# A change to a kernel

A Trainium2 kernel in raw Bass. Each change is traced through the code before it is run; then its result is given, and at the end why.

## The inputs

From the reference program:

~~~python
D_MODEL = 2048
BATCH = 1
SEQ = 512
DEPTH = 1
DEC_BATCH = 8
DEC_SEQ = 1
PAST_LEN = 4096
PAGE_SIZE = 128
MIX_WIDTH = D_MODEL
W_LRU = MIX_WIDTH // 2
LRU_HEADS = 8
LRU_HD = W_LRU // LRU_HEADS
CONV_W = 4
LRU_C = 8.0
W_POOL = MIX_WIDTH - W_LRU
POOL_WINDOWS = (2, 4, 8, 16)
POOL_GROUPS = len(POOL_WINDOWS)
POOL_GD = W_POOL // POOL_GROUPS
POOL_BUF = max(POOL_WINDOWS) - 1
D_FF = 4 * D_MODEL
EPS = 1e-6
kernel_name = "hymba_rglru_pool_decode_step"
_drawn_inputs = setup_inputs
def setup_inputs(seed: int = 0) -> dict:
    key = jax.random.key(seed)
    ks = jax.random.split(key, 24)
    f32 = jnp.float32
    nrm = lambda k, s, sc: jax.random.normal(k, s, f32) * sc
    a0 = jax.random.uniform(ks[10], (DEPTH, W_LRU), f32, 0.9, 0.999)
    base = a0 ** (1.0 / LRU_C)
    lru_lambda = jnp.log(base) - jnp.log1p(-base)
    return {
        "x_prompt": nrm(ks[0], (BATCH, SEQ, D_MODEL), 1.0),
        "x_sample": nrm(ks[1], (DEC_BATCH, DEC_SEQ, D_MODEL), 1.0),
        "state_lru_h": nrm(ks[2], (DEPTH, DEC_BATCH, W_LRU), 0.5),
        "state_conv": nrm(ks[3], (DEPTH, DEC_BATCH, CONV_W - 1, W_LRU), 1.0),
        "state_pool": nrm(ks[4], (DEPTH, DEC_BATCH, POOL_BUF, W_POOL), 1.0),
        "norm_mix_g": 1.0 + nrm(ks[5], (DEPTH, D_MODEL), 0.02),
        "w_in": nrm(ks[6], (DEPTH, D_MODEL, 2 * W_LRU + W_POOL), D_MODEL ** -0.5),
        "conv_w": nrm(ks[7], (DEPTH, CONV_W, W_LRU), CONV_W ** -0.5),
        "conv_b": nrm(ks[8], (DEPTH, W_LRU), 0.01),
        "w_rg_a": nrm(ks[9], (DEPTH, LRU_HEADS, LRU_HD, LRU_HD), LRU_HD ** -0.5),
        "b_rg_a": nrm(ks[11], (DEPTH, W_LRU), 0.01),
        "w_rg_x": nrm(ks[12], (DEPTH, LRU_HEADS, LRU_HD, LRU_HD), LRU_HD ** -0.5),
        "b_rg_x": nrm(ks[13], (DEPTH, W_LRU), 0.01),
        "lru_lambda": lru_lambda,
        "w_pool": nrm(ks[14], (DEPTH, POOL_GROUPS, POOL_GD, POOL_GD), POOL_GD ** -0.5),
        "pool_scale": 0.5 + nrm(ks[15], (DEPTH, W_POOL), 0.05),
        "w_out": nrm(ks[16], (DEPTH, MIX_WIDTH, D_MODEL), MIX_WIDTH ** -0.5),
        "norm_mlp_g": 1.0 + nrm(ks[17], (DEPTH, D_MODEL), 0.02),
        "w_up": nrm(ks[18], (DEPTH, D_MODEL, D_FF), D_MODEL ** -0.5),
        "w_down": nrm(ks[19], (DEPTH, D_FF, D_MODEL), D_FF ** -0.5),
        "norm_final_g": 1.0 + nrm(ks[20], (D_MODEL,), 0.02),
    }
def setup_inputs(seed=0):
    import zlib
    import numpy as np
    out = dict(_drawn_inputs(seed))
    spreads = {}
    factors = {'b_rg_a': 23.486, 'b_rg_x': 8.0, 'norm_mlp_g': 3.25, 'norm_final_g': 8.248}
    for name, (base, spread) in spreads.items():
        noise = np.random.default_rng([zlib.crc32(name.encode()), seed]).standard_normal(out[name].shape)
        drawn = base * np.exp(spread * noise) if base else spread * noise
        out[name] = __import__('jax').numpy.asarray(drawn.astype(out[name].dtype))
    for name, factor in factors.items():
        out[name] = (out[name] * factor).astype(out[name].dtype)
    return out
~~~

## The kernel

This version passes the check below. Parts that the changes do not touch are left out, as marked.

~~~python
from contextlib import ExitStack
import concourse.bass as bass
from concourse import mybir
F32 = mybir.dt.float32
F32R = mybir.dt.float32r
ALU = mybir.AluOpType
ACT = mybir.ActivationFunctionType
AX_X = mybir.AxisListType.X
P = 128
D = 2048
KC = D // P
PROMPT = 512
SAMPLES = 8
TOK = PROMPT + SAMPLES
HALF = TOK // 2
W_LRU = 1024
HEADS = W_LRU // P
CONV_W = 4
WINDOWS = (2, 4, 8, 16)
POOL_BUF = 15
GROUPS = 4
EPS = 1e-6
UNIT = 2 * 256
RING = 4
PAIR_UNITS = 8
IN_PAIRS, OUT_PAIRS = 12, 8
HALF_COLS = PROMPT // 2
FF = 8192
KP = KC // 2
UP_PAIRS = FF // 256
# ... lines 31 to 37 stand in the diff
PRODUCT_BANK = (BANK_A, BANK_B, BANK_A, BANK_C, BANK_B, BANK_D, BANK_C)
WARM = 14 * (512,) + 24 * (128,)
PRODUCT_OPENS = (True, True, False, True, False, True, False)
IN_ORDER, LAST_ORDER = tuple(range(PRODUCTS)), (0, 1, 2, 4, 5, 3, 6)
CUTS = ((0, 6, 12, 18, 24, 28, 32), (0, 6, 12, 18, 22, 26, 32), (0, 2, 8, 14, 20, 26, 32), (0, 2, 8, 14, 20, 26, 32),
        (0, 3, 9, 15, 21, 26, 32), (0, 4, 10, 16, 22, 26, 32), (0, 4, 10, 16, 22, 26, 32), (0, 5, 11, 17, 23, 27, 32))
ROUNDS = 4 * ((2, 3, 4, 5, 6, 7, 0, 1),) + ((2, 3, 4, 5, 6, 1, 7, 0), (7, 6, 2, 3, 0, 4, 5, 1))
SEGMENTS = [(n, CUTS[n][g], CUTS[n][g + 1]) for g, order in enumerate(ROUNDS) for n in order]
FINALS = ROUNDS[-1]
FIRST_FINAL, LAST, LAST_N = len(SEGMENTS) - OUT_PAIRS, len(SEGMENTS) - 1, FINALS[-1]
FIRST_USE, LAST_USE = {}, {}
for _s, (_n, _first, _end) in enumerate(SEGMENTS):
    assert 0 < _end - _first <= WINDOW
    for _kp in range(_first, _end):
        FIRST_USE.setdefault(_kp, _s)
        LAST_USE[_kp] = _s
UP_Q = PRODUCTS * UP_PAIRS
# ... lines 55 to 67 left out
SENT = {}
for _m in range(UP_PAIRS):
    SENT[_m] = SENT.get(_m - 2, 0) + 16 * (3 if in_odd_place(_m) else 2)
# ... lines 71 to 77 stand in the diff
AUX_AT = W_AT + 3 * RING * UNIT * 4
LAST_AT = AUX_AT + 3 * UNIT * 4
ARENA = max(LAST_AT + (1 + SAMPLES + 3 + SAMPLES + POOL_BUF + SAMPLES) * HEADS * 4, AUX_AT + 4 * 2 * 256 * 4)
FORM_SET = FORMS * HALF * 4
PAIR_BYTES = 2 * TOK * 4
STAGE_AT = 6 * 2 * FORM_SET
FREE_Y = 2 * FORM_SET
ROWS_BYTES = KP * 256 * 4
D_ROWS, SHORT_ROWS = WINDOW * 256 * 4, 2 * 256 * 4
D_SLOT = 2 * WINDOW * P * 4
# ... lines 88 to 94 left out
ROWS_OF = {}
# ... lines 96 to 98 left out
    ROWS_OF[_name] = _at
# ... lines 100 to 106 left out
        self.eng, self.sem, self.count, self.shift = eng, sem, 0, 0
# ... lines 108 to 117 left out
        self.shift, self.count = self.saved, self.base + turns * self.per_turn
def build(nc, x_prompt, x_sample, state_lru_h, state_conv, state_pool, norm_mix_g, w_in, conv_w, conv_b,
# ... lines 120 to 122 left out
    with ExitStack() as ctx:
        def sb(name, shape, dt=F32):
            return ctx.enter_context(nc.sbuf_tensor(name, shape, dt))
        def sem(name):
            return ctx.enter_context(nc.semaphore(name))
        sb("arena", [P, ARENA // 4])
        arena_at = nc.sbuf_base - ARENA
        def at_byte(name, offset, shape, dt=F32):
            return nc.alloc_sbuf_tensor_at(name, shape, dt, offset=arena_at + offset)
# ... lines 132 to 139 left out
        aux_raw = at_byte("aux_raw", AUX_AT, [P, UNIT])
# ... lines 141 to 148 left out
        sets = [at_byte(f"forms{o}", o * 2 * FORM_SET, [P, 2, FORMS, HALF], F32R) for o in range(6)]
# ... lines 150 to 158 left out
        slot_at = (Y_LOW_AT + FREE_Y, Y_LOW_AT + FREE_Y + 2 * KP * P * 4, W_AT + 2 * KP * 256 * 4)
        u_high = [at_byte(f"u_high{b}", at, [P, KP, P], F32R) for b, at in enumerate(slot_at)]
        u_low = [at_byte(f"u_low{b}", at + KP * P * 4, [P, KP, P], F32R) for b, at in enumerate(slot_at)]
        parts = at_byte("product_parts", STAGE_AT + 2 * PAIR_BYTES, [P, 4, HALF])
        p1_copy, p5_copy, p57, u2 = (parts[:, n] for n in range(4))
        f_out = [at_byte(f"f_out{b}", STAGE_AT + b * PAIR_BYTES, [P, 4, HALF]) for b in range(2)]
        even_sums = at_byte("even_sums", AUX_AT + KP * P * 4, [P, 3, HALF])
        odd_sums = at_byte("odd_sums", Y_HIGH_AT + FREE_Y + 2 * ROWS_BYTES, [P, 2, HALF])
# ... lines 167 to 173 stand in the diff
        d_even += [at_byte(f"d_even{b}", at, [P, 2, 256]) for b, at in ((2, AUX_AT), (3, AUX_AT + 2 * SHORT_ROWS))]
        d_odd += [at_byte(f"d_odd{b}", at, [P, 2, 256]) for b, at in
                  ((2, AUX_AT + SHORT_ROWS), (3, AUX_AT + 3 * SHORT_ROWS))]
# ... lines 177 to 185 stand in the diff
        ones = sb("ones", [P, P])
        vec = sb("vec", [P, P])
        half_bias = sb("half_bias", [P, 2 * HEADS])
        lru_c = sb("lru_c", [P, 2, HEADS])
        tiny = sb("tiny", [P, 4, HEADS])
        xs_t = sb("xs_t", [P, P])
        xs_rows = sb("xs_rows", [P, P])
# ... lines 193 to 197 left out
        ps = ctx.enter_context(nc.psum_tensor("ps", [P, 8, 512], F32))
        flat = area[:].rearrange("p k t -> p (k t)")
        x_rows = flat[:, 0:4 * D].rearrange("p (t d) -> p t d", t=4)
        STATE_CHUNKS = 3 + SAMPLES
        state_rows = flat[:, 0:STATE_CHUNKS * P].rearrange("p (n f) -> p n f", n=STATE_CHUNKS)
        at = [0]
# ... lines 204 to 213 left out
        at[0] = 0
        pool_in, sum_a, sum_b = work(PEXT), work(PEXT), work(PEXT)
        pooled, head_fix = work(TOK), work(POOL_BUF)
        sample_squares = aux_raw[:].rearrange("p (a t) -> p a t", a=4)
        samples_y, samples_out = xs_rows, xs_t
        x_t_dram = nc.dram_tensor("x_t_spill", (KC, P, PROMPT), F32).ap()
        sums_dram = nc.dram_tensor("sums_spill", (OUT_PAIRS, P, 4, HALF), F32).ap()
# ... lines 221 to 227 stand in the diff
        hi_ready, lo_ready, unit_used = sem("hi_ready"), sem("lo_ready"), sem("unit_used")
# ... lines 229 to 245 left out
                                                       sem("pool_mm"))
# ... lines 247 to 252 stand in the diff
        rows_in = [[sem(f"{which}_rows_in{b}") for b in range(2)] for which in ("even", "odd")]
        t_ready = {r: sem(f"t_ready{r}") for r in (1, 3, 5, 6)}
        u_hi, u_lo, u_used = sem("u_hi"), sem("u_lo"), sem("u_used")
        p1_copied, p5_copied, p57_ready, u2_ready = sem("p1_copied"), sem("p5_copied"), sem("p57_ready"), sem("u2_ready")
        c11_ready, c_ready, f_relu, f_ready = sem("c11_ready"), sem("c_ready"), sem("f_relu"), sem("f_ready")
        f_out_sent = [sem(f"f_out_sent{b}") for b in range(2)]
# ... lines 259 to 267 stand in the diff
        last_added = sem("last_added")
        halves_scaled, half_total, half_mean, half_root, half_rstd = (
            sem("halves_scaled"), sem("half_total"), sem("half_mean"), sem("half_root"), sem("half_rstd"))
        states_stored = sem("states_stored")
# ... lines 272 to 289 left out
        def blocks_at(q):
# ... lines 291 to 293 left out
            else:
                seg = (q - UP_Q) // PRODUCTS
                first, end = SEGMENTS[seg][1:]
# ... lines 297 to 301 left out
        def slot_of(q):
            if q < UP_Q:
                return u_high[q % SLOTS][:], u_low[q % SLOTS][:]
            first, end = SEGMENTS[(q - UP_Q) // PRODUCTS][1:]
            return d_high[q % SLOTS][:, 0:end - first, :], d_low[q % SLOTS][:, 0:end - first, :]
        def halves(v):
            return v.rearrange("p (a t) -> p a t", a=2)
        def column(name, c, step=None):
            return vec[:, bass.ds(ROWS_OF[name] + c, 1)]
        w_in_v = w_in[0].rearrange("(k p) e -> p k e", p=P)
# ... lines 312 to 317 stand in the diff
            return slot if slot < HEADS else HEADS + 2 * pool_group((slot - HEADS) // 2) + slot % 2
        block = ctx.enter_context(nc.Block())
        @block.sync
        def _(sp):
# ... lines 322 to 338 stand in the diff
                    sp.wait_ge(lo_ready, 8 * n + (j - 3))
                    sp.sem_inc(loads, 1)
                sp.dma_start(raw[:, j % RING, :].rearrange("p (k e) -> p k e", k=2), src).then_inc(raw_in[j % RING], 16)
            def load_heads(i):
                sp.dma_start(aux_raw[:, 0:256].rearrange("p (h e) -> p h e", h=2),
                             w_rg_a[0, bass.ds(2 * i, 2)].rearrange("h p e -> p h e")).then_inc(aux_in, 16)
                sp.dma_start(aux_raw[:, 256:512].rearrange("p (h e) -> p h e", h=2),
# ... lines 346 to 348 left out
            def heads_turn(i, first):
                for j in range(RING + 2 if first else 0, PAIR_UNITS):
                    load_x_unit(i, j)
                if first:
                    sp.wait_ge(small_t, 1)
# ... lines 354 to 395 left out
            for seg, (n, first, end) in enumerate(SEGMENTS):
                for i, rows in enumerate((d_even, d_odd)):
# ... lines 398 to 401 left out
                    elif seg == 2:
                        sp.wait_ge(u_used, UP_Q)
                    elif seg == 3:
                        sp.wait_ge(u_lo, first_q(2))
                    else:
                        sp.wait_ge(u_lo, first_q(seg - 2) + (4 if i == 0 else 7))
                    sp.dma_start(rows[rows_set(seg)][:, 0:end - first, :],
                                 w_down_v[:, i, first:end, 256 * n:256 * n + 256]).then_inc(d_rows_in[i][seg % 4], 16)
            for m, (c, t) in enumerate(OUT_TILES):
                sp.wait_ge(y_even if m % 2 == 0 else y_odd, m // 2 + 1)
                sp.dma_start(y_prompt[0, t * P:(t + 1) * P, c * 512:(c + 1) * 512], y_rows[:, m, :]).then_inc(y_stored, 16)
            sp.wait_ge(y_even, 9)
            sp.dma_start(y_sample.rearrange("b s (c f) -> (b s c) f", f=P), samples_out[:]).then_inc(y_stored, 16)
            sp.wait_ge(y_stored, 16 * 17)
        @block.gpsimd
        def _(pool):
            pool.memset(ident[:], 0.0).then_inc(ident_ready, 1)
# ... lines 419 to 426 stand in the diff
                if k == STATE_CHUNKS + 1:
# ... lines 428 to 431 left out
                    pool.dma_start(state_rows[0:96, 1:3, :],
# ... lines 433 to 438 stand in the diff
            for s in spilled:
                pool.wait_ge(s, 16 * 4)
            def load_x2(o):
                pool.dma_start(x2[o % 2][:, :, 0:PROMPT],
                               x_t_dram[2 * o:2 * o + 2].rearrange("k p t -> p k t")).then_inc(x_back[o % 2], 16)
# ... lines 444 to 446 left out
            rows = aux_raw[:].rearrange("p (n f) -> p n f", n=4)
            pool.dma_start(lru_prompt[0, 0, :].rearrange("(c f) -> c f", f=P), rows[0:8, 0, :]).then_inc(states_stored, 16)
            pool.dma_start(lru_sample[0].rearrange("b (c f) -> (b c) f", f=P), rows[8:72, 0, :]).then_inc(states_stored, 16)
            pool.dma_start(conv_prompt[0, 0].rearrange("k (c f) -> (k c) f", f=P), rows[0:24, 1, :]).then_inc(states_stored, 16)
            for b in range(SAMPLES):
                pool.dma_start(conv_sample[0, b, 2, :].rearrange("(c f) -> c f", f=P),
                               rows[24 + 8 * b:32 + 8 * b, 1, :]).then_inc(states_stored, 16)
            pool.dma_start(pool_prompt[0, 0].rearrange("k (c f) -> (k c) f", f=P), rows[0:120, 2, :]).then_inc(states_stored, 16)
            for b in range(SAMPLES):
                pool.dma_start(pool_sample[0, b, POOL_BUF - 1, :].rearrange("(c f) -> c f", f=P),
                               rows[8 * b:8 * b + 8, 3, :]).then_inc(states_stored, 16)
            for o in range(OUT_PAIRS):
                pool.wait_ge(pair_evac, 5 + o)
                pool.dma_start(sums_dram[o], x2[o % 2][:].rearrange("p k (a t) -> p (k a) t", a=2)).then_inc(x2_out[o % 2], 16)
                if o < OUT_PAIRS - 2:
                    pool.wait_ge(blocks_ready, 2 * o + 2)
# ... lines 463 to 485 stand in the diff
                pool.dma_start(parts_dram[m, :, 0], f_high).then_inc(split_sent, 16)
                pool.dma_start(to[:, 0:4, :], f_out[m % 2][:]).then_inc(f_out_sent[m % 2], 16)
                if not in_odd_place(m):
                    pool.dma_start(to[:, 4:FORMS, :], (end_sums if m == UP_PAIRS - 1 else even_sums)[:]).then_inc(f_out_sent[m % 2], 16)
                else:
                    pool.dma_start(to[:, 4:6, :], odd_sums[:]).then_inc(f_out_sent[m % 2], 16)
# ... lines 492 to 510 stand in the diff
                    if SENT_FOR[kp] == seg:
                        load_forms(kp)
# ... lines 513 to 519 stand in the diff
                    pool.wait_ge(u_used, first_q(FIRST_FINAL))
                else:
                    pool.wait_ge(f_out_sent[0], SENT[UP_PAIRS - 2])
                    pool.wait_ge(f_out_sent[1], SENT[UP_PAIRS - 1])
                pool.dma_start(x3[n][:].rearrange("p k (a t) -> p (k a) t", a=2), sums_dram[n]).then_inc(x3_in[i], 16)
            pool.wait_ge(states_stored, 16 * (6 + 2 * SAMPLES))
        @block.tensor
        def _(pe):
            def unit(n, j, buf, high, low):
# ... lines 529 to 531 left out
                for kk in range(2):
                    k = 2 * j + kk
                    first, last = k == 0, k == KC - 1
                    for t in range(2):
                        wh, wl = (w[:, s, kk, t * P:(t + 1) * P] for w in (w_high, w_low))
# ... lines 537 to 542 left out
                        for a in range(2):
                            out = ps[:, 4 * buf + 2 * t + a, 0:HALF]
                            mm = pe.matmul(out, wl, high[:, k, a * HALF:(a + 1) * HALF], start=False, stop=last)
                mm.then_inc(unit_used, 1)
            def split_product(banks, w_col, terms, done):
                for a in range(2):
                    out = ps[:, banks + a, 0:HALF]
                    for m, (slot, col) in enumerate(terms):
                        wh, wl = aux_high[:, col:col + P], aux_low[:, col:col + P]
                        xh = y_high[:, bass.ds(slot, 1), a * HALF:(a + 1) * HALF]
                        xl = y_low[:, bass.ds(slot, 1), a * HALF:(a + 1) * HALF]
                        pe.matmul(out, wh, xh, start=(m == 0), stop=False)
                        pe.matmul(out, wh, xl, start=False, stop=False)
                        mm = pe.matmul(out, wl, xh, start=False, stop=(m == len(terms) - 1))
# ... lines 557 to 568 left out
            def pool_product(n):
# ... lines 570 to 573 left out
                slots = (HEADS + 2 * n, HEADS + 2 * n + 1)
                for t in range(2):
# ... lines 576 to 582 stand in the diff
                for t in range(4):
# ... lines 584 to 595 stand in the diff
            pe.wait_ge(xs_lo, 1)
            for j in range(PAIR_UNITS):
                if 1 <= j < PAIR_UNITS - 1:
                    turn_x(2 * j + 2)
                    turn_x(2 * j + 3)
                if j == PAIR_UNITS - 1:
                    pe.wait_ge(x_staged, KC)
# ... lines 603 to 611 left out
                    for b in range(SAMPLES):
                        mm = pe.transpose(ps[:, 5 + b // 4, 120 * (b % 4):120 * (b % 4) + 120], state_rows[0:120, 3 + b, :],
# ... lines 614 to 661 left out
            for m, (rows, last) in enumerate(((72, lru_last[:]), (88, conv_last[:]), (120, pool_last[:, 0:POOL_BUF, :]),
                                              (64, pool_last[:, POOL_BUF:POOL_BUF + SAMPLES, :]))):
                pe.transpose(ps[0:rows, 4 + m, 0:P], last.rearrange("p j c -> p (j c)"), ident[:]).then_inc(last_t, 1)
# ... lines 665 to 672 left out
            def product(m, r):
                q = PRODUCTS * m + (LAST_ORDER.index(r) if m == ALL_M - 1 else r)
                form, bank_at = PRODUCT_FORM[r], 4 * (m % 2) + PRODUCT_BANK[r]
                out = ps[:, bank_at, 0:HALF]
                wh, wl = slot_of(q)
                tiles = [(s_high[k], s_low[k]) for k in range(KP)]
                if m >= UP_PAIRS:
# ... lines 680 to 689 stand in the diff
                if m >= 2 and r == 5:
# ... lines 691 to 693 left out
                if r == 4:
# ... lines 695 to 708 stand in the diff
            for n in WARM:
                x = s_high[0][:, S3:S3 + (2 if n > HALF else 1), 0:min(n, PROMPT // 2)]
                pe.matmul(ps[:, BANK_D, 0:n], s_high[0][:, A11, 0:P], x, start=True, stop=True)
            for m in range(UP_PAIRS):
                if m == 1:
                    pe.wait_ge(mean_ready, 2)
                for r in range(PRODUCTS):
                    product(m, r)
                    if m == 0 and r == 2:
                        pe.wait_ge(sq_summed, OUT_PAIRS)
                        pe.wait_ge(pair_evac, 12)
                        for a in range(2):
                            for t in range(2):
                                mm = pe.matmul(ps[:, 4 + a, 0:HALF], ones[:], scratch[:, 2 + t, a * HALF:(a + 1) * HALF],
                                               start=(t == 0), stop=(t == 1))
                        mm.then_inc(total_ready, 1)
# ... lines 725 to 729 left out
            def totals(half, col, tiles):
                for t in (2 * half, 2 * half + 1):
                    for a in range(2):
                        mm = pe.matmul(ps[:, 0, col + t:col + t + 1], scratch[:, tiles + a, t * P:(t + 1) * P], ones[:, 0:1],
                                       start=(a == 0), stop=(a == 1))
                return mm
            def turn_back(m):
# ... lines 737 to 746 left out
                for f in range(4):
                    mm = pe.transpose(ps[:, OUT_BANKS[m % 7], f * P:(f + 1) * P], x3[2 * c + f // 2][:, f % 2, t * P:(t + 1) * P],
# ... lines 749 to 771 left out
            pe.transpose(ps[:, 0, P:2 * P], samples_y[:], ident[:]).then_inc(y_t, 1)
# ... lines 773 to 778 stand in the diff
                    act.wait_ge(unit_used, 8 * n + (j - 3))
                act.activation(w_high[:, j % RING].rearrange("p k e -> p (k e)"), raw[:, j % RING, :],
                               ACT.Copy).then_inc(hi_ready, 1)
            def convert_aux(m, landed, user, used):
                act.wait_ge(aux_in, landed)
                if user is not None:
                    act.wait_ge(user, used)
                act.activation(aux_high[:], aux_raw[:], ACT.Copy).then_inc(aux_hi, 1)
            def root(m):
                act.wait_ge(mean_ready, m)
# ... lines 789 to 795 stand in the diff
                                   accum_out=sq_parts[:, t, b:b + 1]).then_inc(sumsq_ready, 1)
# ... lines 797 to 926 left out
            def weights_high(q):
# ... lines 928 to 930 left out
                else:
                    act.wait_ge(u_used, q - SLOTS + 1)
# ... lines 933 to 940 left out
            def f_free(m):
                seg = m - UP_PAIRS
# ... lines 943 to 949 stand in the diff
                    act.wait_ge(f_out_sent[m % 2], SENT[m - 2])
                else:
                    act.wait_ge(x2_out[m], 16 * (OUT_PAIRS // 2))
                    act.wait_ge(out_sq, OUT_PAIRS - 1 + m)
                    act.wait_ge(blocks_ready, 2 * (OUT_PAIRS - 1 + m))
            def up_copies(q):
                m, r = divmod(q, PRODUCTS)
                if r == 3:
                    act.wait_ge(u_used, PRODUCTS * m + 1)
# ... lines 959 to 1010 left out
            def last_square(tile, half):
                at = slice(half * HALF, (half + 1) * HALF)
                act.activation(scratch[:, tile, at], x3[LAST_N][:, tile, at], ACT.Square).then_inc(out_sq, 1)
            def last_scale(half):
                act.wait_ge(out_sq, 2 * OUT_PAIRS + 1 + 2 * half)
                at = slice(half * HALF, (half + 1) * HALF)
# ... lines 1017 to 1024 left out
            def y_tile(m):
                act.wait_ge(half_rstd, 1 + OUT_TILES[m][1] // 2)
                act.wait_ge(y_t, m + 1)
                act.activation(y_rows[:, m, :], ps[:, OUT_BANKS[m % 7], :], ACT.Copy,
                               scale=r_final[:, 3, OUT_TILES[m][1]:OUT_TILES[m][1] + 1]).then_inc(y_even, 1)
# ... lines 1030 to 1075 left out
        def _(dve):
# ... lines 1077 to 1221 left out
            def softplus(part):
                lam = vec[:, ROWS_OF["lam"]:ROWS_OF["lam"] + HEADS]
# ... lines 1224 to 1261 left out
            lam = vec[:, ROWS_OF["lam"]:ROWS_OF["lam"] + HEADS]
            b_a = ROWS_OF["b_a"]
# ... lines 1264 to 1333 left out
            def pool_steps(n, j):
# ... lines 1335 to 1337 left out
                if j == 3:
# ... lines 1339 to 1357 left out
                    src, dst, other, width = pool_in, sum_a, sum_b, 1
                    while width < w:
# ... lines 1360 to 1362 left out
                        src, dst, other, width = dst, other, dst, 2 * width
# ... lines 1364 to 1437 left out
            for n in range(OUT_PAIRS):
                for j in range(PAIR_UNITS):
# ... lines 1440 to 1449 left out
                    if n == 1 and j == 2:
                        dve.wait_ge(last_t, 4)
                        for m, rows in enumerate((72, 88, 120, 64)):
                            dve.tensor_copy(aux_raw[0:rows, m * P:(m + 1) * P], ps[0:rows, 4 + m, 0:P]).then_inc(last_copied, 1)
# ... lines 1454 to 1461 left out
            def block_sums(m, r):
                q = PRODUCTS * m
                b11, b12, b21, b22, sum_at = blocks_at(q)
                if m < UP_PAIRS:
                    landed, count = (rows_in[0][m % 2], rows_in[1][m % 2]), 16 * (m // 2 + 1)
                else:
                    seg = m - UP_PAIRS
                    landed, count = (d_rows_in[0][seg % 4], d_rows_in[1][seg % 4]), 16 * (seg // 4 + 1)
                if r == 1:
                    dve.wait_ge(landed[0], count)
                    if m == 0:
                        dve.wait_ge(states_stored, 16 * (6 + 2 * SAMPLES))
                    else:
                        dve.wait_ge(u_hi, q - 1)
                        dve.wait_ge(u_lo, q - 1)
                    dve.tensor_tensor(sum_at, b12, b11, ALU.subtract).then_inc(t_ready[1], 1)
                if r == 3:
                    dve.wait_ge(landed[1], count)
                    dve.wait_ge(t_ready[1], m + 1)
                    dve.tensor_tensor(b12, b22, b12, ALU.subtract).then_inc(t_ready[3], 1)
                if r == 5:
                    dve.wait_ge(t_ready[3], m + 1)
                    dve.wait_ge(u_hi, q + 2)
                    dve.wait_ge(u_lo, q + 2)
# ... lines 1486 to 1491 left out
            def weights_low(q):
# ... lines 1493 to 1496 left out
                high, low = slot_of(q)
                dve.tensor_tensor(low, weights_of(q), high.bitcast(F32), ALU.subtract).then_inc(u_lo, 1)
            def up_sums(q):
                m, r = divmod(q, PRODUCTS)
                if r == 6 and m < ALL_M - 1:
                    dve.wait_ge(p5_copied, m + 1)
                    dve.wait_ge(u_used, PRODUCTS * m + 4)
# ... lines 1504 to 1506 left out
                if r == 1:
                    dve.wait_ge(p1_copied, m)
                    dve.wait_ge(u_used, PRODUCTS * m - 1)
# ... lines 1510 to 1512 left out
                if r == 2:
                    c = m - 1
                    seg = c - UP_PAIRS
                    dve.wait_ge(u_used, PRODUCTS * m)
                    dve.wait_ge(u2_ready, m)
# ... lines 1518 to 1524 stand in the diff
                        dve.wait_ge(x2_out[c], 16 * (OUT_PAIRS // 2))
# ... lines 1526 to 1571 left out
            def split_low(m):
                dve.wait_ge(f_summed, m + 1)
                for n, (part, first, end) in enumerate(split_parts(m)):
                    dve.wait_ge(split_hi, split_count(m) + n + 1)
                    if end == FORMS:
                        settle()
                    ins = dve.tensor_tensor(part.bitcast(F32R), part, f_high[:, first:end, :], ALU.subtract)
                    if end < FORMS:
                        step(ins)
# ... lines 1581 to 1587 stand in the diff
            def final(i):
                if i == 0:
# ... lines 1590 to 1595 left out
            def final_half(half):
                at = slice(half * HALF, (half + 1) * HALF)
                dve.wait_ge(out_sq, 2 * OUT_PAIRS - 1)
                dve.wait_ge(final_sq, OUT_PAIRS - 2)
                dve.tensor_tensor(scratch[:, 2:4, at], scratch[:, 2:4, at], scratch[:, 0:2, at], ALU.add).then_inc(final_sq, 1)
# ... lines 1601 to 1650 left out
            def y_tile(m):
                dve.wait_ge(half_rstd, 1 + OUT_TILES[m][1] // 2)
                dve.wait_ge(y_t, m + 1)
                dve.tensor_scalar(y_rows[:, m, :], ps[:, OUT_BANKS[m % 7], :],
                                  r_final[:, 3, OUT_TILES[m][1]:OUT_TILES[m][1] + 1], None, ALU.mult).then_inc(y_odd, 1)
# ... lines 1656 to 1674 left out
            dve.wait_ge(states_stored, 16 * (6 + 2 * SAMPLES))
# ... lines 1676 to 1684 left out
            dve.wait_ge(u_used, ALL_Q)
            dve.tensor_tensor(x[:, 1, :], ps[:, bank_of + BANK_C, 0:HALF], x[:, 1, :], ALU.add).then_inc(x3_ready, 1)
            dve.wait_ge(x3_ready, OUT_PAIRS)
            dve.tensor_tensor(by_sample[2], tails[0], tails[0], ALU.mult).then_inc(samples_sq, 1)
# ... lines 1689 to 1698 stand in the diff
        "w_down", "norm_final_g"]
_OUTS = [(1, 512, 2048), (8, 1, 2048), (1, 1, 1024), (1, 1, 3, 1024), (1, 1, 15, 1024), (1, 8, 1024), (1, 8, 3, 1024),
# ... lines 1701 to 1712 left out
    for i, shape in enumerate(_OUTS):
# ... lines 1714 to 1717 left out
~~~

## The check

Each version is built for the chip and then run in the instruction-level simulator with its race detector on. The run must end, and the outputs must be finite and agree with the reference within bounds. A version can fail by a data race, a semaphore race, a deadlock, NaN or inf, wrong values, a read of memory that it has not written, or a refusal by the build. The simulator fills memory that was never written with NaN and refuses most reads of bytes that still belong to an earlier tile.

## Change 1, to the kernel above

~~~diff
--- before.py
+++ after.py
@@ -31,7 +31,7 @@
 DOWN_KP = FF // 256
 PRODUCTS, FORMS = 7, 7
 SLOTS, WINDOW, D_SETS = 3, 6, 8
-PIECES = ((0, 3), (3, FORMS))
+PIECES, PIECES_1 = ((0, 3), (3, FORMS)), ((0, 3), (4, 5), (5, FORMS), (3, 4))
 A11, S3, A12, A22, S1, S2, S4 = range(FORMS)
 PRODUCT_FORM = (A11, S1, A12, S3, S4, S2, A22)
 BANK_A, BANK_C, BANK_B, BANK_D = range(4)
@@ -71,7 +71,7 @@
 GROUP_ORDER = sorted(range(4), key=lambda c: max(FINALS.index(2 * c), FINALS.index(2 * c + 1)))
 GROUP_READY = [max(FINALS.index(2 * c), FINALS.index(2 * c + 1)) + 1 for c in GROUP_ORDER]
 OUT_TILES = [(c, 2 * half + t) for half in range(2) for c in GROUP_ORDER for t in range(2)]
-OUT_BANKS, LATE_TOTALS = (1, 2, 3, 4, 6, 7, 5), 3
+OUT_BANKS, LATE_TOTALS = (1, 2, 3, 4, 6, 7, 5), 5
 HALF_COLUMNS = ((0, 2), (2, 5))
 H_HIGH_AT, H_LOW_AT, WORK_AT, Y_HIGH_AT, Y_LOW_AT = (n * KC * TOK * 4 for n in range(5))
 W_AT = 5 * KC * TOK * 4
@@ -167,7 +167,7 @@
         odd_sum = at_byte("odd_sum", Y_LOW_AT + FREE_Y + 2 * ROWS_BYTES, [P, HALF])
         end_sums = at_byte("end_sums", STAGE_AT, [P, 3, HALF])
         f_forms = [at_byte(f"f_forms{b}", at, [P, 2, FORMS, HALF], F32R) for b, at in ((0, Y_HIGH_AT + FREE_Y), (1, W_AT))]
-        f_forms += sets[1:] + [at_byte("f_forms7", Y_HIGH_AT, [P, 2, FORMS, HALF], F32R)]
+        f_forms = [f_forms[0], sets[1], f_forms[1]] + sets[2:] + [at_byte("f_forms7", Y_HIGH_AT, [P, 2, FORMS, HALF], F32R)]
         d_sum = at_byte("d_sum", Y_HIGH_AT + 2 * FREE_Y, [P, WINDOW, P])
         d_even = [at_byte(f"d_even{b}", at, [P, WINDOW, 256]) for b, at in enumerate((0, AUX_AT))]
         d_odd = [at_byte(f"d_odd{b}", at, [P, WINDOW, 256]) for b, at in enumerate((D_ROWS, Y_LOW_AT))]
@@ -177,9 +177,9 @@
         d_high = [at_byte(f"d_high{b}", at, [P, WINDOW, P], F32R) for b, at in enumerate(slot_at)]
         d_low = [at_byte(f"d_low{b}", at + D_SLOT // 2, [P, WINDOW, P], F32R) for b, at in enumerate(slot_at)]
         part_out = [at_byte(f"part_out{b}", Y_LOW_AT + D_ROWS + b * PAIR_BYTES, [P, 4, HALF]) for b in range(2)]
-        x3_at = [slot_at[1] + D_SLOT] + [at + b * PAIR_BYTES for at in (Y_HIGH_AT + FREE_Y, W_AT) for b in range(3)] + [STAGE_AT]
+        x3_at = [slot_at[1] + D_SLOT] + [at + b * PAIR_BYTES for at in (Y_HIGH_AT + FREE_Y, 2 * FORM_SET) for b in range(3)] + [STAGE_AT]
         x3 = {n: at_byte(f"x3_{n}", at, [P, 2, TOK]) for n, at in zip(FINALS, x3_at)}
-        y_rows = at_byte("y_rows", 2 * FORM_SET, [P, 16, PROMPT])
+        y_rows = at_byte("y_rows", 4 * FORM_SET, [P, 16, PROMPT])
         rstd = sb("rstd", [P, TOK])
         scratch = sb("scratch", [P, 4, TOK])
         ident = sb("ident", [P, P])
@@ -221,7 +221,9 @@
         parts_dram = nc.dram_tensor("f_parts_spill", (DOWN_KP, P, 2, FORMS, HALF), F32).ap()
         f_high = scratch[:].rearrange("p k (a t) -> p (k a) t", a=2)[:, 0:FORMS, :]
         vectors_in, xs_in, states_in = sem("vectors_in"), sem("xs_in"), sem("states_in")
-        x_in = [sem(f"x_in{b}") for b in range(4)]
+        x_in = [None] + [sem(f"x_in{b}") for b in range(1, 4)]
+        x_first = [sem(f"x_first{n}") for n in range(2)]
+        vectors_pool = sem("vectors_pool")
         raw_in = [sem(f"raw_in{s}") for s in range(RING)]
         loads = sem("loads")
         aux_in, aux_hi, aux_lo = sem("aux_in"), sem("aux_hi"), sem("aux_lo")
@@ -247,6 +249,8 @@
         last_ready, last_t, last_copied = sem("last_ready"), sem("last_t"), sem("last_copied")
         x_back = [sem(f"x_back{b}") for b in range(2)]
         x2_out = [sem(f"x2_out{b}") for b in range(2)]
+        def sums_sent(count):
+            return 16 * (OUT_PAIRS // 2 + count)
         pair_evac = sem("pair_evac")
         blocks_ready, sums_ready, out_sq, sq_summed = sem("blocks_ready"), sem("sums_ready"), sem("out_sq"), sem("sq_summed")
         s_hi, s_lo = sem("s_hi"), sem("s_lo")
@@ -259,9 +263,11 @@
         f_sq, r2_ready = sem("f_sq"), sem("r2_ready")
         d_rows_in = [[sem(f"d_{which}_in{b}") for b in range(4)] for which in ("even", "odd")]
         f_summed, split_hi, split_sent = sem("f_summed"), sem("split_hi"), sem("split_sent")
-        forms_in = [[sem(f"forms_in{kp}_{piece}") for piece in range(len(PIECES))] for kp in range(D_SETS)]
-        sums_sent = [sem(f"sums_sent{b}") for b in range(2)]
-        x3_in, x3_ready = [sem(f"x3_in{i}") for i in range(OUT_PAIRS)], sem("x3_ready")
+        forms_in = [[sem(f"forms_in{kp}_{piece}") for piece in range(len(PIECES_1 if kp == 1 else PIECES))]
+                    for kp in range(D_SETS)]
+        x3_in, x3_ready = x_back + [sem(f"x3_in{i}") for i in range(2, OUT_PAIRS)], sem("x3_ready")
+        def x3_landed(i):
+            return 16 * (OUT_PAIRS // 2 + 1) if i < 2 else 16
         final_sq, final_scaled = sem("final_sq"), sem("final_scaled")
         y_t, y_even, y_odd = sem("y_t"), sem("y_even"), sem("y_odd")
         y_stored, samples_sq, samples_ready = sem("y_stored"), sem("samples_sq"), sem("samples_ready")
@@ -312,6 +318,11 @@
         w_out_v = w_out[0].rearrange("(k p) e -> p k e", p=P)
         w_up_v = w_up[0].rearrange("(u i p) e -> p i u e", p=P, i=2)
         w_down_v = w_down[0].rearrange("(u i p) e -> p i u e", p=P, i=2)
+        def small_rows(name):
+            a = ROWS_OF[name]
+            return aux_raw[a:a + {"conv_w": CONV_W * HEADS, "g_mix": KC, "g_mlp": KC, "g_final": KC}.get(name, HEADS), 0:P]
+        def by_tile(v):
+            return v.rearrange("(c f) -> c f", f=P)
         def pool_group(n):
             return len(WINDOWS) - 1 - n
         def y_row(slot):
@@ -322,17 +333,13 @@
             def load_x(b):
                 sp.dma_start(x_rows[:, :, b * 512:(b + 1) * 512],
                              x_prompt[0, :, b * 512:(b + 1) * 512].rearrange("(t p) d -> p t d", p=P)).then_inc(x_in[b], 16)
-            load_x(0)
-            for name, src in (("g_mix", norm_mix_g[0]), ("g_mlp", norm_mlp_g[0]), ("g_final", norm_final_g),
-                              ("conv_b", conv_b[0]), ("b_a", b_rg_a[0]), ("b_x", b_rg_x[0]),
-                              ("lam", lru_lambda[0]), ("pool_scale", pool_scale[0])):
-                rows = src.rearrange("(c f) -> c f", f=P)
-                a = ROWS_OF[name]
-                sp.dma_start(aux_raw[a:a + rows.shape[0], 0:P], rows).then_inc(vectors_in, 16)
-            a = ROWS_OF["conv_w"]
-            sp.dma_start(aux_raw[a:a + CONV_W * HEADS, 0:P],
-                         conv_w[0].rearrange("k (c f) -> (k c) f", f=P)).then_inc(vectors_in, 16)
-            sp.dma_start(xs_rows[:], x_sample.rearrange("b s (c f) -> (b s c) f", f=P)).then_inc(xs_in, 16)
+            def load_x_first(n):
+                sp.dma_start(x_rows[:, :, n * 256:(n + 1) * 256],
+                             x_prompt[0, :, n * 256:(n + 1) * 256].rearrange("(t p) d -> p t d", p=P)).then_inc(x_first[n], 16)
+            load_x_first(0)
+            for name, src in (("b_a", b_rg_a[0]), ("b_x", b_rg_x[0]), ("lam", lru_lambda[0])):
+                sp.dma_start(small_rows(name), by_tile(src)).then_inc(vectors_in, 16)
+            load_x_first(1)
             def load(n, j, src, first=False):
                 if not first:
                     sp.wait_ge(hi_ready, 8 * n + (j - 3))
@@ -419,8 +426,8 @@
             pool.wait_ge(ident_ready, 1)
             pool.affine_select(out=ident[:], in_=ident[:], compare_op=ALU.not_equal, fill=1.0, base=0,
                                pattern=[[-1, P]], channel_multiplier=1).then_inc(ident_ready, 1)
-            pool.dma_start(conv_sample[0, :, 0:2, :], state_conv[0, :, 1:3, :]).then_inc(states_stored, 16)
-            pool.dma_start(pool_sample[0, :, 0:POOL_BUF - 1, :], state_pool[0, :, 1:POOL_BUF, :]).then_inc(states_stored, 16)
+            pool.dma_start(small_rows("conv_b"), by_tile(conv_b[0])).then_inc(vectors_pool, 16)
+            pool.dma_start(small_rows("pool_scale"), by_tile(pool_scale[0])).then_inc(vectors_pool, 16)
             for k in range(KC):
                 pool.wait_ge(x_staged, k + 1)
                 pool.dma_start(x_t_dram[k], scratch[:, k % 4, 0:PROMPT]).then_inc(spilled[k % 4], 16)
@@ -433,6 +440,8 @@
                                    state_conv[0].rearrange("(t b) k (c f) -> (b k c) t f", t=2, f=P)).then_inc(states_in, 16)
                     pool.dma_start(state_rows[0:120, 3:11, :],
                                    state_pool[0].rearrange("b k (c f) -> (k c) b f", f=P)).then_inc(states_in, 16)
+            pool.dma_start(conv_sample[0, :, 0:2, :], state_conv[0, :, 1:3, :]).then_inc(states_stored, 16)
+            pool.dma_start(pool_sample[0, :, 0:POOL_BUF - 1, :], state_pool[0, :, 1:POOL_BUF, :]).then_inc(states_stored, 16)
             pool.wait_ge(pooled_lo, 4)
             pool.wait_ge(pooled_hi, 4)
             pool.wait_ge(last_ready, 1)
@@ -463,23 +472,28 @@
                     pool.wait_ge(out_sq, o + 1)
                     pool.wait_ge(x2_out[o % 2], 16 * (o // 2 + 1))
                     load_x2(o + 2)
-            def load_forms(kp, pieces=range(len(PIECES))):
+            def load_piece(kp, piece):
+                first, end = (PIECES_1 if kp == 1 else PIECES)[piece]
+                pool.dma_start(f_forms[kp % D_SETS][:, :, first:end, :].bitcast(F32),
+                               parts_dram[kp, :, :, first:end, :]).then_inc(forms_in[kp % D_SETS][piece], 16)
+            def load_forms(kp):
+                pool.wait_ge(split_sent, 16 * (kp + 1))
+                pool.wait_ge(f_out_sent[kp % 2], SENT[kp])
                 if kp == 0:
                     pool.wait_ge(u_lo, UP_Q - PRODUCTS)
                 elif kp == 1:
-                    pool.wait_ge(u_lo, UP_Q)
-                elif kp < D_SETS and 1 not in pieces:
                     pool.wait_ge(u_used, UP_Q - 3)
-                elif kp < D_SETS:
+                else:
                     pool.wait_ge(u_used, UP_Q)
                 if kp >= 4:
                     pool.wait_ge(u_used, first_q(SENT_FOR[kp] + 1))
-                pool.wait_ge(split_sent, 16 * (kp + 1))
-                pool.wait_ge(f_out_sent[kp % 2], SENT[kp])
-                for piece in pieces:
-                    first, end = PIECES[piece]
-                    pool.dma_start(f_forms[kp % D_SETS][:, :, first:end, :].bitcast(F32),
-                                   parts_dram[kp, :, :, first:end, :]).then_inc(forms_in[kp % D_SETS][piece], 16)
+                load_piece(kp, 0)
+                load_piece(kp, 1)
+                if kp == 1:
+                    pool.wait_ge(u_used, UP_Q - 1)
+                    load_piece(kp, 2)
+                    pool.wait_ge(u_used, UP_Q)
+                    load_piece(kp, 3)
             def send_f(m):
                 pool.wait_ge(f_ready, m + 1)
                 to = parts_dram[m, :, 1]
@@ -492,19 +506,17 @@
                     pool.dma_start(to[:, 6, :], odd_sum[:]).then_inc(f_out_sent[m % 2], 16)
             for m in range(UP_PAIRS - 2):
                 send_f(m)
-            load_forms(0)
-            load_forms(2, (0,))
-            load_forms(1)
-            load_forms(2, (1,))
-            load_forms(3)
-            send_f(UP_PAIRS - 2)
+            for kp in range(4):
+                load_forms(kp)
             def send_sums(seg):
                 pool.wait_ge(c_ready, UP_PAIRS + seg + 1)
                 pool.wait_ge(c11_ready, UP_PAIRS + seg + 1)
                 pool.dma_start(sums_dram[SEGMENTS[seg][0]].rearrange("p r t -> p (r t)"),
                                part_out[seg % 2][:].rearrange("p r t -> p (r t)"),
-                               accum_op=ALU.add).then_inc(sums_sent[seg % 2], 16)
+                               accum_op=ALU.add).then_inc(x2_out[seg % 2], 16)
             for seg in range(FIRST_FINAL):
+                if seg == 1:
+                    send_f(UP_PAIRS - 2)
                 if seg == SUMS_SEG:
                     send_f(UP_PAIRS - 1)
                 for kp in range(4, DOWN_KP):
@@ -513,7 +525,7 @@
                 send_sums(seg)
             for i, n in enumerate(FINALS):
                 before = max(seg for seg in range(FIRST_FINAL) if SEGMENTS[seg][0] == n)
-                pool.wait_ge(sums_sent[before % 2], 16 * (before // 2 + 1))
+                pool.wait_ge(x2_out[before % 2], sums_sent(before // 2 + 1))
                 if i == 0:
                     pool.wait_ge(u_lo, first_q(2))
                 elif i < OUT_PAIRS - 1:
@@ -576,7 +588,9 @@
                     split_product(4 * (n % 2) + 2 * t, None, [(slots[k], k * 256 + t * P) for k in range(2)],
                                   pool_mm if t == 1 else None)
             def turn_x(k):
-                if k % 4 == 0:
+                if k < 4 and k % 2 == 0:
+                    pe.wait_ge(x_first[k // 2], 16)
+                elif k % 4 == 0:
                     pe.wait_ge(x_in[k // 4], 16)
                 if k >= 3:
                     pe.wait_ge(x_staged, k - 2)
@@ -584,12 +598,14 @@
                     mm = pe.transpose(ps[:, 4 + k % 3, t * P:(t + 1) * P], x_rows[:, t, k * P:(k + 1) * P], ident[:])
                 mm.then_inc(x_t, 1)
             pe.wait_ge(ident_ready, 2)
-            for k in range(3):
+            for k in range(2):
                 turn_x(k)
-            pe.wait_ge(vectors_in, 16 * 9)
+            pe.wait_ge(vectors_pool, 16 * 2)
+            pe.wait_ge(vectors_in, 16 * 7)
             pe.transpose(ps[:, 3, 0:VECTORS], aux_raw[0:VECTORS, 0:P], ident[0:VECTORS, 0:VECTORS]).then_inc(small_t, 1)
             pe.wait_ge(xs_in, 16)
             pe.transpose(ps[:, 3, P:2 * P], xs_rows[:], ident[:]).then_inc(small_t, 1)
+            turn_x(2)
             turn_x(3)
             pe.wait_ge(small_copied, 2)
             pe.wait_ge(xs_hi, 1)
@@ -680,10 +696,9 @@
                     _, first, end = SEGMENTS[m - UP_PAIRS]
                     tiles = [(v[:, 0], v[:, 1]) for v in (f_forms[kp % D_SETS] for kp in range(first, end))]
                     for kp in range(first, end):
-                        if FIRST_USE[kp] == m - UP_PAIRS and r < 2:
-                            pe.wait_ge(forms_in[kp % D_SETS][r], 16 * (kp // D_SETS + 1))
+                        if FIRST_USE[kp] == m - UP_PAIRS and r in ((0, 1, 4, 6) if kp == 1 else (0, 1)):
+                            pe.wait_ge(forms_in[kp % D_SETS][(0, 1, 4, 6).index(r)], 16 * (kp // D_SETS + 1))
                 pe.wait_ge(u_hi, q + 1)
-                pe.wait_ge(u_lo, q + 1)
                 if m >= 2 and r == 0:
                     pe.wait_ge(c11_ready, m - 1)
                     pe.wait_ge(c_ready, m - 1)
@@ -695,14 +710,18 @@
                     pe.wait_ge(p5_copied, m + 1)
                 if r == 6:
                     pe.wait_ge(p57_ready, m + 1)
-                for k, (high, low) in enumerate(tiles):
-                    if m == 0 and r == 0:
+                steps = [(kind, k) for kind in range(3) for k in range(len(tiles))]
+                if q == 0 or 1 <= m < UP_PAIRS:
+                    steps = [(kind, k) for k in range(len(tiles)) for kind in range(3)]
+                for at, (kind, k) in enumerate(steps):
+                    if q == 0 and kind == 0:
                         pe.wait_ge(s_hi, 2 * k + 2)
                         pe.wait_ge(s_lo, 2 * k + 2)
-                    xh, xl, last = high[:, form, :], low[:, form, :], k == len(tiles) - 1
-                    pe.matmul(out, wh[:, k, :], xh, start=(PRODUCT_OPENS[r] and k == 0), stop=False, skip_group_check=True)
-                    pe.matmul(out, wh[:, k, :], xl, start=False, stop=False, skip_group_check=True)
-                    mm = pe.matmul(out, wl[:, k, :], xh, start=False, stop=last, skip_group_check=True)
+                    if kind == 2 and k == 0:
+                        pe.wait_ge(u_lo, q + 1)
+                    w, x = wl if kind == 2 else wh, tiles[k][1 if kind == 1 else 0]
+                    mm = pe.matmul(out, w[:, k, :], x[:, form, :], start=(PRODUCT_OPENS[r] and at == 0), stop=at == len(steps) - 1,
+                                   skip_group_check=True)
                 mm.then_inc(u_used, 1)
             pe.wait_ge(pair_evac, 11)
             pe.wait_ge(s_hi, 2)
@@ -773,6 +792,11 @@
         @block.scalar
         def _(act):
             order = Order(act, act_order)
+            act.dma_start(small_rows("g_mix"), by_tile(norm_mix_g[0])).then_inc(vectors_in, 16)
+            act.dma_start(small_rows("conv_w"), conv_w[0].rearrange("k (c f) -> (k c) f", f=P)).then_inc(vectors_in, 16)
+            act.dma_start(xs_rows[:], x_sample.rearrange("b s (c f) -> (b s c) f", f=P)).then_inc(xs_in, 16)
+            act.dma_start(small_rows("g_mlp"), by_tile(norm_mlp_g[0])).then_inc(vectors_in, 16)
+            act.dma_start(small_rows("g_final"), by_tile(norm_final_g)).then_inc(vectors_in, 16)
             def convert(n, j, first=False):
                 act.wait_ge(raw_in[j % RING], 32 * n + 16 * (j // RING + 1))
                 if not first:
@@ -789,7 +813,8 @@
                 act.activation(scratch[:, 1, :], scratch[:, 0, :], ACT.Sqrt).then_inc(root_ready, 1)
             def squares(j):
                 b = j // 2
-                act.wait_ge(x_in[b], 16)
+                for landed in x_first if b == 0 else x_in[b:b + 1]:
+                    act.wait_ge(landed, 16)
                 for t in (2 * (j % 2), 2 * (j % 2) + 1):
                     act.wait_ge(sumsq_ready, 4 * b + t + 1)
                     act.activation(ps[:, 7, :], x_rows[:, t, b * 512:(b + 1) * 512], ACT.Square,
@@ -943,7 +968,7 @@
                 if seg >= FIRST_FINAL + 2:
                     act.wait_ge(x3_ready, seg - FIRST_FINAL - 1)
                 elif seg >= 2:
-                    act.wait_ge(sums_sent[seg % 2], 16 * (seg // 2))
+                    act.wait_ge(x2_out[seg % 2], sums_sent(seg // 2))
                 elif m >= UP_PAIRS:
                     act.wait_ge(u_used, UP_Q)
                 elif m >= 2:
@@ -1518,7 +1543,7 @@
                     if seg >= FIRST_FINAL + 2:
                         dve.wait_ge(x3_ready, seg - FIRST_FINAL - 1)
                     elif seg >= 2:
-                        dve.wait_ge(sums_sent[seg % 2], 16 * (seg // 2))
+                        dve.wait_ge(x2_out[seg % 2], sums_sent(seg // 2))
                     elif 2 <= c < UP_PAIRS:
                         dve.wait_ge(f_out_sent[c % 2], SENT[c - 2])
                     elif c < 2:
@@ -1581,7 +1606,7 @@
                 ins.then_inc(f_ready, 1)
             def pair_final(i):
                 seg, x = FIRST_FINAL + i, x3[FINALS[i]][:].rearrange("p k (a t) -> p (k a) t", a=2)
-                dve.wait_ge(x3_in[i], 16)
+                dve.wait_ge(x3_in[i], x3_landed(i))
                 dve.wait_ge(c_ready, UP_PAIRS + seg + 1)
                 dve.wait_ge(c11_ready, UP_PAIRS + seg + 1)
                 dve.tensor_tensor(x, part_out[seg % 2][:], x, ALU.add).then_inc(x3_ready, 1)
@@ -1689,10 +1714,10 @@
             dve.wait_ge(samples_sq, 3)
             dve.tensor_tensor(sample_squares[:, 0, :], sample_squares[:, 0, :], sample_squares[:, 2, :],
                               ALU.add).then_inc(samples_sq, 1)
-            y_tile(1)
-            y_tile(3)
+            for m in (1, 3, 5):
+                y_tile(m)
             half_norm(1)
-            for m in range(5, 16, 2):
+            for m in range(7, 16, 2):
                 y_tile(m)
 _INS = ["x_prompt", "x_sample", "state_lru_h", "state_conv", "state_pool", "norm_mix_g", "w_in", "conv_w", "conv_b",
         "w_rg_a", "b_rg_a", "w_rg_x", "b_rg_x", "lru_lambda", "w_pool", "pool_scale", "w_out", "norm_mlp_g", "w_up",
~~~

### Trace

1. The hunks, in order.
 - `PIECES_1` adds a four-piece split for kp 1.
 - `LATE_TOTALS` goes 3 to 5; DVE's tail now does y_tile 1, 3, 5 before `half_norm(1)`.
 - `f_forms` is reordered: kp 1 gets `sets[1]`, kp 2 gets the tile at W_AT.
 - `x3_at` moves three tiles from W_AT to 2*FORM_SET; `y_rows` moves to 4*FORM_SET.
 - `x_in[0]` becomes `x_first[0..1]`; `vectors_pool` is added.
 - `sums_sent` is merged into `x2_out`; the first two `x3_in` are merged into `x_back`.
 - The small vector loads are spread over SP, ACT and Pool, and two state DMAs move later on Pool.
 - `load_forms` is rewritten, and `send_f(UP_PAIRS - 2)` moves to seg 1.
 - PE's start order, its forms waits, its `u_lo` wait and its matmul order change.

2. Vector loads. `vectors_in` receives b_a, b_x, lam from SP (3) and g_mix, conv_w, g_mlp, g_final from ACT (4), which is 7. PE waits `16 * 7`, the full sum, so completion order does not matter. `vectors_pool` receives conv_b and pool_scale, and PE waits 32. Row counts in `small_rows` are 32 for conv_w, 16 for each g, 8 for each other: 32+48+40 = 120, the same nine vectors. `xs_in` has one sender, and PE waits 16. Every row is loaded before the transpose.

3. First x columns. `load_x_first(0)` fills columns 0..255 (k = 0, 1), and `load_x_first(1)` fills 256..511 (k = 2, 3). `turn_x(0)` waits x_first[0], `turn_x(2)` waits x_first[1], and `turn_x(4)` waits x_in[1]. k = 1 and 3 ride on PE's earlier wait. `squares` waits both for b = 0. The remaining `load_x(b)` calls are left out.

4. Can PE's new start order block? Turns 0 and 1 write banks 4 and 5, the small transposes bank 3, turn 2 bank 6, and turn 3 waits `x_staged >= 1` before bank 4. The small transposes wait only for DMAs and `ident_ready`, so turn 2 always arrives. The later `small_copied` wait stands after turn 3, as before.

5. State DMAs. `states_stored` gets 2 + 1+1+1+8+1+8 = 22 increments, equal to `6 + 2 * SAMPLES`. The moved copies write rows 0:2 and 0:POOL_BUF-1, while the later ones write row 2 and the last row. They are disjoint.

6. Does kp 1 overwrite up operands still being read? `PRODUCT_FORM` gives r = 0..6 forms 0, 4, 2, 1, 6, 5, 3. After `u_used >= UP_Q - 3`, products r = 0..3 of the last up pair are finished, so forms 0, 4, 2, 1 are free. Pieces (0,3) and (4,5) write exactly 0, 1, 2, 4. After UP_Q-1, r = 4 and 5 are done and piece (5,7) goes out. After UP_Q, piece (3,4) goes out. Every write follows its last reader.

7. Readers of those pieces. kp 1 is first used in seg 0 (n = 2, range 0..2). r = 0 waits sem 0 (forms 0..2), r = 1 sem 1 (form 4), r = 4 sem 2 (forms 5, 6), r = 6 sem 3 (form 3). r = 2 and 3 read forms 2 and 1, under sem 0. For kp 9 only sems 0 and 1 are raised, and the wait is `16 * (9 // 8 + 1)` = 32, as delivered.

8. kp 2 at W_AT. The tile is 14560 bytes, below slot 2 at W_AT+16384. Its load now waits `u_used >= UP_Q`. Each PE product includes its `u_lo` wait, so every up weight has been split by then. kp 3 (`sets[2]`) and kp 4..7 wait UP_Q too.

9. x3 and y_rows. A FORM_SET is 7*260*4 = 7280 bytes. Three x3 tiles take 14560..27040, inside `sets[1]`, now the home of kp 1, 9, 17, 25. Final segments begin at kp 26 or later, and the loads wait `u_used >= first_q(FIRST_FINAL)`, so kp 25 is dead. `y_rows` takes 29120..61888, past those tiles, over sets 2, 3 and part of 4 (kp 27, 28, 29). `y_tile` waits `half_rstd` and `y_t`. The transposes feeding y_t are issued by PE in program order in a routine defined after `product`; the call site is left out. MATMULs start and complete in program order, the Trainium skill's TensorE page states, so once those transposes follow the products the overlay is safe.

10. Merged `x2_out`. Eight sends of x2 leave 64 on each parity. `send_sums(seg)` then makes it 16*(4 + seg//2 + 1). ACT and DVE at seg wait 16*(4 + seg//2): for seg 2, 80, which is seg 0's send; for seg 38, 368, which is seg 36's. Could two sends share a semaphore in flight, the danger the Trainium skill's DMA page describes? The seg+2 send needs `c_ready` of seg+2, whose part_out write waited for seg's send, so only one is outstanding. The x2 sends are complete first, through `x2_out[m]` waited to 64.

11. `x_back`. Four `load_x2` per parity give 64, the x3 loads for i = 0, 1 give 80, and `x3_landed` is 16*5 = 80. The x3 loads come long after the x2 waits. The semaphore count is unchanged: +2 x_first, +1 vectors_pool, +2 forms, -1 x_in, -2 sums_sent, -2 x3_in = 0.

12. Matmul order. For kind-major steps, kinds 0 and 1 read only `wh`, covered by `u_hi`. `u_lo` is waited at kind 2, k 0, before any `wl` read in either order. At q = 0 the k-major order keeps `s_hi` and `s_lo` per k, at kind 0. Start falls on the first step and stop on the last, so one opening flag per bank is kept.

13. Does moving send_f(30) close a cycle? Pool now runs `send_sums(0)` first, waiting for `c_ready >= 33`, produced during seg 1 at r = 2 (`c = m - 1`). Anything seg 1 needs from send_f(30) up to that r = 2 step would deadlock. Seg 1's d rows sit at AUX_AT+4096, over `even_sums` if set 3 is theirs; SP's waits for seg 0 and 1, `in_odd_place(30)`, and the place of split(31) are left out. The printed waits on the path, `f_free` for seg 0 and 1 (`u_used >= UP_Q`) and `load_forms` for early kp, need no send of pair 30. No printed line makes a cycle, but this stays the open risk.

14. Tail. y_tile(5) is a half-0 tile and needs y_t 6. Banks repeat only from m = 7, so PE reaches turn 5 without waiting for late y tiles. The total's bank 0 is outside OUT_BANKS. The placement of PE's late totals is left out.

15. Weighing: no printed line shows a fault. The riskiest new access is kp 1 landing in `sets[1]` under the last up products; it is closed by the staged `u_used` waits in `load_forms`. If something fails, a deadlock through the delayed `send_f(UP_PAIRS - 2)` would be met first. The forecast is a pass.

Verdict before the run: it passes the check (chance of passing: 69 in 100).

### Result

The version failed with a data race.

~~~text
RaceCondition: Single-core race (core 0)
WRITE(d_sum_96) without proper synchronization with prior op READ(odd_sums_90) that updates f_out_sent0 to 512, but this WRITE only waited on f_out_sent0 >= 480. The prior op is SDMA packets on SWDGE queue 0 (qPoolDynamic) engines 0,1,2,3,4,5,6,7,8,9,10,11,12,13,14,15 (#177 on engine 0).
Prior Instruction I-1206 :  PL DMACopy out=[dt.float32@f_parts_spill_set+13980460:[[3640, 128], [1, 520]]] in=[dt.float32@odd_sums_90_set:[[520, 128], [1, 520]]] queue=qPoolDynamic mode=Copy oob_is_err=True cce_op=AluOpType.bypass single_packet=False ant_dge_precooked=False  update:S[f_out_sent0]+=16
Current Instruction I-24114 : DVE TensorTensor wait:S[u_lo]>=244 out=[dt.float32@d_sum_96_set:[[768, 128], [1, 512]]] in=[dt.float32@d_even1_98_set+128:[[1536, 128], [256, 4], [1, 128]], dt.float32@d_even1_98_set:[[1536, 128], [256, 4], [1, 128]]] op=AluOpType.subtract  update:S[t_ready1]++1
~~~

## Trying a fix

DVE's write of `d_sum` is not ordered after Pool's read of `odd_sums`. The read's DRAM offset 13980460 is pair 30, forms 4:6. `u_lo` >= 244 is q - 1, so m = 35, segment 3, four row blocks. Counted from `Y_HIGH_AT`, `d_sum` then covers 29120..31168, while `odd_sums` starts at 30944; three blocks end at 30656. DVE knows only 480, `SENT[28]`; the read raises the count to 512. The change moved `send_f(UP_PAIRS - 2)` behind `send_sums(0)`, so that send's completion, likely the former cover, no longer vouches for the read. DVE must wait for 528, `SENT[30]`, before segment 3's sum. Waiting there keeps the moved send; its full count also covers pair 30's `f_out` and `odd_sum` reads for later DVE writes.

~~~diff
--- before.py
+++ after.py
@@ -1500,4 +1500,6 @@
                         dve.wait_ge(u_hi, q - 1)
                         dve.wait_ge(u_lo, q - 1)
+                    if m == UP_PAIRS + 3:
+                        dve.wait_ge(f_out_sent[0], SENT[UP_PAIRS - 2])
                     dve.tensor_tensor(sum_at, b12, b11, ALU.subtract).then_inc(t_ready[1], 1)
                 if r == 3:
~~~

528 is the semaphore's final count, so it vouches for all three sends of pair 30, and later segments follow in DVE's order. The new risk is a cycle: the send needs `f_ready` 31, and `send_sums(0)` before it needs `c_ready` 33, made at m = 33. The passing kernel likely had both before m = 35, and no space or semaphore is added. A second fault behind the first, in left-out lines, is the larger doubt; a pass is expected. Chance of passing: 80 in 100.

The patched version passed the check.

The pass confirms that the added wait closes the reported race, without a deadlock; the patched version was not run on a chip. The patch cures the fault and keeps the delayed send: segment 3's first sum now awaits pair 30's three sends. "DVE must wait" is too strong: putting the send back before the segment loop would also restore the old order. What covered the read before remains a guess at left-out lines.

## Why change 1 failed

The rule at work is on the Trainium skill's DMA page: of a DMA's own semaphore, only the full completion count shows that DMA done. Before the change the send stood ahead of `send_sums(0)` on Pool's queue, and within one ring a later packet's write comes after an earlier packet's read. Nothing is ordered across engines, but a DMA on Pool's queue posts its increments from all 16, so the full count of `send_sums(0)` also showed those earlier reads done. `f_free` awaits `send_sums(0)` at segment 2, the likely protection; its call is not printed. A chip could spill overwritten sums; not run.

The trace in hindsight. Step 13 is where it went wrong. It took up the move of `send_f(UP_PAIRS - 2)` but asked only whether it "close[s] a cycle". It assumed that a send without a deadlock is a safe send, and never listed the send's SBUF sources and their next writers. It looked briefly at `even_sums` and not at `odd_sums`.

The waits were there to be checked. The `f_out_sent` waits of `f_free` and of DVE's r = 2 branch use `SENT[m - 2]` or `SENT[c - 2]` only below `UP_PAIRS`, and the printed lines of `block_sums` in the failing version have none. Among its printed lines only the load of kp 30 and the last x3 load wait for `SENT[UP_PAIRS - 2]`, far too late.

Step 15 forecast a pass and ranked a deadlock first, the wrong kind of failure. Its "no printed line shows a fault" passed over the printed addresses of `d_sum` and `odd_sums`, which overlap. It also named kp 1 in `sets[1]` as the riskiest new access, while the access that failed was the delayed send's read of `odd_sums`. The counts recomputed in steps 6, 9, 10 and 11 hold.

To carry over. When a DMA that reads SBUF is moved later on its queue, list every byte range it reads, find the next writer of each aliased range, and require that this writer be ordered after the read. A wait on that DMA's full completion count does this, and so does a wait on the full count of a later DMA that writes behind it on every ring the read uses.
